# A change to a kernel

A Trainium2 kernel in Tile. Each change is traced through the code before it is run; then its result is given, and at the end why.

## The inputs

From the reference program:

~~~python
D_MODEL = 1024
BATCH = 1
SEQ = 512
DEPTH = 2
GRID_W = 64
CTX_LEN = 256
EPS = 1e-6
F32 = jnp.float32
W_SSM = 256
SSM_GROUP = 16
SSM_GROUPS = W_SSM // SSM_GROUP
SSM_STATE = 64
W_LRU = 256
LRU_BLOCKS = 8
LRU_BLOCK = W_LRU // LRU_BLOCKS
LRU_CONV = 4
LRU_PAD = (2, 1)
LRU_C = 8.0
DA_HEADS = 4
DA_HEAD = 32
DA_VDIM = 2 * DA_HEAD
W_DA = DA_HEADS * DA_VDIM
ROPE_BASE = 10000.0
Q_BLOCK = 128
LAMBDA_INIT_BASE = 0.8
LAMBDA_INIT_AMP = 0.6
LAMBDA_INIT_RATE = 0.3
GLA_HEADS = 4
GLA_DK = 32
GLA_DV = 64
W_GLA = GLA_HEADS * GLA_DV
GLA_RANK = 16
GLA_TAU = 16.0
GLA_CHUNK = 64
N_BRANCH = 4
W_BRANCH = 256
D_FF = 2816
FFN_CONV = 3
FFN_PAD = (1, 1)
IN_TOTAL = sum(s for _, s in IN_LAYOUT)
ALL_PIECES = tuple(n for n, _ in IN_LAYOUT)
CTX_STATE_PIECES = ('ssm_u', 'lru_x', 'da_k', 'da_v', 'gla_k', 'gla_v', 'gla_a')
kernel_name = 'hybrid_gated_s5_rglru_diffattn_gla_dit'
~~~

The reference program's inputs, by name, type and shape:

~~~text
x: float32 [1, 512, 1024]
c: float32 [1, 1024]
ctx: float32 [1, 256, 1024]
c_ctx: float32 [1024]
w_ada: float32 [2, 1024, 6144]
b_ada: float32 [2, 6144]
norm1_g: float32 [2, 1024]
norm2_g: float32 [2, 1024]
w_in: float32 [2, 1024, 6432]
ssm_lam_re: float32 [2, 2, 16, 64]
ssm_lam_im: float32 [2, 2, 16, 64]
ssm_log_step: float32 [2, 2, 16]
ssm_b_re: float32 [2, 2, 16, 64, 16]
ssm_b_im: float32 [2, 2, 16, 64, 16]
ssm_c_re: float32 [2, 2, 16, 16, 64]
ssm_c_im: float32 [2, 2, 16, 16, 64]
ssm_d: float32 [2, 256]
ssm_w_glu: float32 [2, 256, 256]
lru_conv_w: float32 [2, 4, 256]
lru_conv_b: float32 [2, 256]
lru_wr: float32 [2, 2, 8, 32, 32]
lru_br: float32 [2, 2, 256]
lru_wi: float32 [2, 2, 8, 32, 32]
lru_bi: float32 [2, 2, 256]
lru_lam: float32 [2, 2, 256]
da_q_norm: float32 [2, 32]
da_k_norm: float32 [2, 32]
da_lam: float32 [2, 4, 32]
da_out_norm: float32 [2, 64]
gla_wa2: float32 [2, 2, 16, 128]
gla_ba: float32 [2, 2, 128]
gla_out_norm: float32 [2, 64]
w_branch: float32 [2, 4, 256, 1024]
w_out: float32 [2, 1024, 1024]
w_up: float32 [2, 1024, 5632]
ffn_conv_w: float32 [2, 3, 2816]
ffn_conv_b: float32 [2, 2816]
w_down: float32 [2, 2816, 1024]
~~~

## The kernel

This version passes the check below. Parts that the changes do not touch are left out, as marked.

~~~python
import math
from contextlib import ExitStack, nullcontext
import concourse.bass as bass
import concourse.tile as tile
from concourse import mybir
from concourse._compat import with_exitstack
F32 = mybir.dt.float32
F32R = mybir.dt.float32r
I32 = mybir.dt.int32
AF = mybir.ActivationFunctionType
ALU = mybir.AluOpType
AX = mybir.AxisListType
PSUM = bass.MemoryType.PSUM
DRAM = bass.MemoryType.DRAM
P = 128
D = 1024
KT = 8
NLAT = 512
NCTX = 256
T = NLAT + NCTX
DEPTH = 2
DFF = 2816
FT = DFF // P
EPS = 1e-6
LRU_C = 8.0
DA_HEAD = 32
GLA_DK = 32
NCH = T // 8
LN2_HI = 0.693145751953125
LN2_LO = 1.42860676533018e-06
TWO_PI = (6.28125, 0.0019350051879882812, 3.019916e-07)
MAGIC = 12582912.0
MIXER_FIRST = 1000000
PREP_LAST = 2000
DA_AHEAD = 2
EARLY = 6
VEC = (('b_ada', 48), ('norm1', 8), ('norm2', 8), ('ffn_w', 66), ('ffn_b', 22),
       ('lru_cw', 8), ('lru_cb', 2), ('lru_br', 4), ('lru_bi', 4), ('lru_lam', 4),
       ('q_g', 1), ('k_g', 1), ('da_out', 1), ('gla_ba', 2), ('gla_out', 1), ('da_lam', 4),
       ('lam_re', 16), ('lam_im', 16), ('log_step', 16))
VOFF = {}
NV = 0
for _n, _s in VEC:
    VOFF[_n] = (NV, _s)
    NV += _s
ORDER = ('x', 'cT', 'w_ada', 'w_in', 'w_v', 'w_ga', 'w_branch', 'w_out', 'w_up', 'w_down', 'vec',
         's5_b', 's5_c', 's5_d', 'w_glu', 'lru_w', 'gla_wa2', 'consts', 'masks', 'rope', 'cmask')
CONST = (('ident', 128), ('ones', 1), ('bo32', 128), ('bo64', 128), ('eye16', 16), ('sel', 2), ('hm', 4))
COFF = {}
NC = 0
for _n, _s in CONST:
    COFF[_n] = (NC, _s)
    NC += _s
def f32(ap):
    return ap.bitcast(F32)
@with_exitstack
def backbone(ctx, tc, xT, cT, w_ada, w_in, w_v, w_ga, w_branch, w_out, w_up, w_down, vec,
             s5_b, s5_c, s5_d, w_glu, lru_w, gla_wa2, consts, masks, rope, cmask, out, dbg=None):
    nc = tc.nc
    dbg = dbg or {}
    cpool = ctx.enter_context(tc.tile_pool(name="const", bufs=1))
    hp = ctx.enter_context(tc.tile_pool(name="hp", bufs=1))
    wp = ctx.enter_context(tc.tile_pool(name="wp", bufs=3))
    gp_ = ctx.enter_context(tc.tile_pool(name="gp", bufs=25))
    sp = ctx.enter_context(tc.tile_pool(name="sp", bufs=3))
    dp = ctx.enter_context(tc.tile_pool(name="dp", bufs=1, space=DRAM))
    psum = ctx.enter_context(tc.tile_pool(name="psum", bufs=1, space=PSUM))
    def X(name):
        return gp_.tile([P, T], F32, tag="xa", name=name, bufs=8)
    def Y(name, dt=F32):
        return gp_.tile([P, T], dt, tag="y", name=name, bufs=4)
    def Z(name, shape=None, dt=F32):
        return gp_.tile(shape or [P, T], dt, tag="z", name=name, bufs=8)
    def G(name, shape=None, dt=F32):
        return gp_.tile(shape or [P, T], dt, tag="m", name=name, bufs=8)
    def H(name, shape=None, dt=F32):
        return gp_.tile(shape or [P, 512], dt, tag="h", name=name, bufs=6)
    def Q(name, shape=None, dt=F32):
        return gp_.tile(shape or [P, 256], dt, tag="q", name=name, bufs=5)
    def S(name, n, dt=F32, bufs=2):
        return sp.tile([P, n], dt, tag=name, name=name, bufs=bufs)
    def PF(name):
        return psum.tile([P, 512], F32, tag="f", name=name, bufs=3)
    def PS(name):
        return psum.tile([P, 512], F32, tag="s", name=name, bufs=2)
    def P3(name):
        return psum.tile([P, 3, 512], F32, tag="w", name=name, bufs=1)
    def dump(name, ap):
        if name in dbg:
            n = ap.shape[1] if name[1:2] in "hx" or name[0] in "h" else ap.shape[1]
            if "1_" in name and name[0] != "h":
                n = NLAT
            nc.sync.dma_start(dbg[name][:, :n], ap[:, :n])
    c_raw = cpool.tile([P, KT, 2], F32, name="c_raw")
    nc.sync.dma_start(c_raw, cT)
    vt = [cpool.tile([P, NV], F32, name=f"vec{l}") for l in range(DEPTH)]
    for l in range(DEPTH):
        nc.sync.dma_start(vt[l], vec[l])
    cst = cpool.tile([P, NC], F32, name="cst")
    nc.sync.dma_start(cst, consts)
    def C(n):
        o, s = COFF[n]
        return cst[:, o:o + s]
    msk = cpool.tile([P, 2, P], I32, name="msk")
    ident = C('ident')
    epsc = cpool.tile([P, 1], F32, name="epsc")
    nc.vector.memset(epsc, EPS)
    tiny = cpool.tile([P, 1], F32, name="tiny")
    nc.vector.memset(tiny, 1e-30)
    def V(l, name):
        o, n = VOFF[name]
        return vt[l][:, o:o + n]
    cs = cpool.tile([P, KT, 32], F32, name="cs")
    nc.vector.memset(cs, 0.0)
    csig = cpool.tile([P, KT, 2], F32, name="csig")
# ... lines 116 to 118 left out
    for l in range(DEPTH):
        t = cpool.tile([P, 3, 4], F32, name=f"lru_s{l}")
        nc.scalar.activation(t[:, 0, :], V(l, 'lru_lam'), AF.Abs)
        lru_s.append([t[:, i, :] for i in range(3)])
    for l in range(DEPTH):
        nc.scalar.activation(lru_s[l][0], lru_s[l][0], AF.Exp, scale=-1.0)
    for l in range(DEPTH):
        nc.scalar.activation(lru_s[l][0], lru_s[l][0], AF.Ln, bias=1.0)
    for l in range(DEPTH):
        hsc, hbr, hbi = lru_s[l]
        nc.vector.tensor_scalar_min(hbr, V(l, 'lru_lam'), 0.0)
# ... lines 130 to 133 left out
    LAT = (0, NLAT)
    CTX = (NLAT, T)
    last = [None]
    def load_raw(src, nk=KT, cols=P, tag="wraw"):
        t = wp.tile([P, nk, cols], F32, tag=tag, name="wraw", bufs=3)
        last[0] = nc.sync.dma_start(t, src).ins
        return t
    def after():
        return tc.issue_after(last[0])
    def load_split(src, nk=KT, cols=P):
        raw = load_raw(src, nk, cols)
        hi = wp.tile([P, nk, cols], F32R, tag="whi", name="whi", bufs=3)
        lo = wp.tile([P, nk, cols], F32R, tag="wlo", name="wlo", bufs=3)
        nc.scalar.copy(hi, raw)
        nc.vector.tensor_sub(lo, raw, f32(hi))
        return hi, lo
    def split(u, hi, lo, lo_t, hi_t, scale=None, eng=None):
        if scale is None:
            nc.scalar.copy(hi[:, lo_t:hi_t], u[:, lo_t:hi_t])
            nc.vector.tensor_sub(lo[:, lo_t:hi_t], u[:, lo_t:hi_t], f32(hi[:, lo_t:hi_t]))
        else:
            nc.scalar.activation(hi[:, lo_t:hi_t], u[:, lo_t:hi_t], AF.Copy, scale=scale)
            nc.vector.scalar_tensor_tensor(lo[:, lo_t:hi_t], u[:, lo_t:hi_t], scale, f32(hi[:, lo_t:hi_t]),
                                           op0=ALU.mult, op1=ALU.subtract)
    def proj(name, w, act, sg, use, c0=0, cut=None):
        whi, wlo = w
        n = len(act)
        for (a, b) in sg:
            ps = PF(name)
            step = cut or b - a
            for c in range(a, b, step):
                d = c + step
                for k in range(n):
                    hi, lo = act[k]
                    for (wt, x_, st, sp_) in ((whi, hi, k == 0, False), (whi, lo, False, False),
                                              (wlo, hi, False, k == n - 1)):
                        nc.tensor.matmul(ps[:, c - a:d - a], wt[:, k, c0:c0 + P], x_[:, c:d], start=st, stop=sp_)
            use(ps[:, 0:b - a], a, b)
    def proj_all(name, loads, act, parts, use, tail=2):
        n = len(loads)
        ws = {}
        for m in range(n - tail):
            w = load_split(*loads[m])
            proj(name, w, act, parts, lambda ps, a, b: use(m, ps, a, b))
        ws = [load_split(*loads[m]) for m in range(n - tail, n)]
        for pt in parts:
            for i, m in enumerate(range(n - tail, n)):
                proj(name, ws[i], act, [pt], lambda ps, a, b: use(m, ps, a, b))
    def proj_tok(l, which, h, name):
        vt_ = [Z(f"{name}{i}", [P, 3, 256]) for i in range(2)]
        w2 = [load_split(w_v[l, which][:, 4 * i:4 * i + 4, :], nk=4, cols=256) for i in range(2)]
        for tt in range(T // P):
            ps = PF("ps_v" + name)
            for k in range(KT):
                hi, lo = h[k]
                whi, wlo = w2[k // 4]
                for (a, wt, st, sp_) in ((hi, whi, k == 0, False), (lo, whi, False, False), (hi, wlo, False, k == KT - 1)):
                    nc.tensor.matmul(ps[:, 0:256], a[:, tt * P:(tt + 1) * P], wt[:, k % 4, :], start=st, stop=sp_)
            nc.scalar.copy(vt_[tt // 3][:, tt % 3, :], ps[:, 0:256])
        return vt_
    def mmf(name, terms, sg, use):
        for (a, b) in sg:
            ps = PS(name)
            for i, (lhsT, rhs) in enumerate(terms):
                nc.tensor.matmul(ps[:, 0:b - a], lhsT, rhs[:, a:b], start=i == 0, stop=i == len(terms) - 1)
            use(ps[:, 0:b - a], a, b)
    mods = [cpool.tile([P, 48, 2], F32, name=f"mod{l}") for l in range(DEPTH)]
    def ada(l, pairs, first=False):
        mod = mods[l]
        def close(pr, ps, sb, prev):
            if ps is None:
                ps = PF("ps_ac")
            for j in range(2):
                with tc.issue_after(prev) if prev is not None else nullcontext():
                    nc.tensor.matmul(ps[:, 2 * P + 2 * j:2 * P + 2 * j + 2], sb[:, j * P:(j + 1) * P], C('sel'),
                                     start=True, stop=True)
            b0 = pr // KT * 2 * KT + pr % KT
            b = slice(b0, b0 + KT + 1, KT)
            nc.vector.tensor_tensor(mod[:, b, :], ps[:, 2 * P:2 * P + 4].rearrange("p (a b) -> p a b", b=2),
                                    V(l, 'b_ada')[:, b].unsqueeze(2).broadcast_to([P, 2, 2]), op=ALU.add)
        pend = None
        for i, pr in enumerate(pairs):
            ps = PF("ps_ada")
            for j in range(2):
                raw = load_raw(w_ada[l, pr, j], nk=4, cols=2 * P, tag=("wraw", "whi", "wlo")[(2 * i + j) % 3] if first else "wraw")
                for g in range(4):
                    mi = nc.tensor.matmul(ps[32 * g:32 * g + 32, 0:2 * P], cs[:, 4 * j + g, :], raw[:, g, :],
                                          start=j == 0, stop=j == 1, tile_position=(0, 32 * g))
                if j == 0 and first:
                    yield mi.ins
            if first:
                sb = gp_.tile([P, 2 * P], F32, tag="gate", name="adas", bufs=2)
            else:
                sb = S("adas", 2 * P)
            nc.scalar.copy(sb, ps[:, 0:2 * P])
            if first:
                if pend is not None:
                    close(*pend, mi.ins)
                pend = (pr, ps, sb)
                yield mi.ins
            else:
                yield
                close(pr, ps, sb, None)
                yield
        if pend is not None:
            close(*pend, None)
    FIRST = range(KT)
    REST = range(KT, 3 * KT)
    def norm_mod(l, x, g, sh, sc, parts, marks=(None, None)):
        mod = mods[l]
        A = S("modA", 16)
        A3 = A.rearrange("p (k i) -> p k i", i=2)
        for k in range(KT):
            nc.vector.tensor_scalar(A3[:, k, :], mod[:, sc * KT + k, :], 1.0, g[:, k:k + 1], ALU.add, ALU.mult)
        res = []
        for k in range(KT):
            hi = hp.tile([P, T], F32R, tag=f"hh{k}", name="hi")
            lo = hp.tile([P, T], F32R, tag=f"hl{k}", name="lo")
            res.append((hi, lo))
        pn = P3("ps_n")
        acc = None
        for k in range(KT):
            sq = G("sq")
            for (a, b) in parts:
                nc.scalar.activation(sq[:, a:b], x[k][:, a:b], AF.Square)
                if acc is not None:
                    nc.vector.tensor_add(sq[:, a:b], acc[:, a:b], sq[:, a:b])
            acc = sq
            if k == KT - 1:
                warm = S("n_warm", 1)
                nc.scalar.activation(warm, sq[:, 0:1], AF.Sqrt)
        ms, rs, nw = S("n_ms", 6), S("n_rs", 6), S("n_nw", 6)
        pr = {}
        for i, (a, b) in enumerate(parts):
            t0, t1 = a // P, b // P
            pt = pn[:, 0, :] if i == 0 else PS("ps_n")
            for t in range(t0, t1):
                with tc.issue_after(marks[0]) if marks[0] is not None else nullcontext():
                    nc.tensor.matmul(pt[:, t:t + 1], acc[:, t * P:(t + 1) * P], C('ones'), start=True, stop=True)
            mv, rv, nv = ms[:, t0:t1], rs[:, t0:t1], nw[:, t0:t1]
            nc.vector.tensor_scalar(mv, pt[:, t0:t1], 1.0 / D, EPS, ALU.mult, ALU.add)
            nc.scalar.activation(rv, mv, AF.Sqrt)
            nc.vector.reciprocal(rv, rv)
            nc.vector.tensor_mul(nv, rv, rv)
            nc.vector.tensor_mul(nv, nv, mv)
            nc.vector.tensor_scalar(nv, nv, -0.5, 1.5, ALU.mult, ALU.add)
            nc.vector.tensor_mul(rv, rv, nv)
            pb = PS("ps_n") if i else None
            for t in range(t0, t1):
                pr[t] = (pb if i else pn[:, 1 + t // 4, :], (t - t0) % 4 * P)
                with tc.issue_after(marks[1]) if marks[1] is not None else nullcontext():
                    nc.tensor.matmul(pr[t][0][:, pr[t][1]:pr[t][1] + P], rs[:, t:t + 1].broadcast_to([P, P]), ident,
                                     start=True, stop=True)
        for (a, b) in parts:
            cuts = [(max(a, c), min(b, d), i) for i, (c, d) in enumerate((LAT, CTX)) if max(a, c) < min(b, d)]
            for k in range(KT):
                hi, lo = res[k]
                full = G("full")
                for (c, d, i) in cuts:
                    pb, o = pr[c // P]
                    nc.vector.tensor_mul(full[:, c:d], x[k][:, c:d], pb[:, o:o + d - c])
                    nc.scalar.activation(full[:, c:d], full[:, c:d], AF.Identity, scale=A3[:, k, i:i + 1],
                                         bias=mod[:, sh * KT + k, i:i + 1])
                nc.scalar.copy(hi[:, a:b], full[:, a:b])
                nc.vector.tensor_sub(lo[:, a:b], full[:, a:b], f32(hi[:, a:b]))
        return res
    def group_rstd(src, bo, n, sg, name):
        a, b = sg[0][0], sg[-1][1]
        sq = G(name + "sq")
        nc.scalar.activation(sq[:, a:b], src[:, a:b], AF.Square)
        r = G(name + "rs")
        def use(ps, a, b):
            nc.scalar.activation(r[:, a:b], ps, AF.Ln, bias=epsc, scale=1.0 / n)
        mmf(name + "ss", [(bo, sq)], sg, use)
        nc.scalar.activation(r[:, a:b], r[:, a:b], AF.Exp, scale=-0.5)
        return r
# ... lines 310 to 324 left out
    def cmul(o_re, o_im, a_re, a_im, b_re, b_im, t1, t2, neg_im=False):
        tt = nc.vector.tensor_tensor
        tt(t1, a_re, b_re, op=ALU.mult)
        tt(t2, a_im, b_im, op=ALU.mult)
        tt(o_re, t1, t2, op=ALU.subtract)
        tt(t1, a_re, b_im, op=ALU.mult)
        tt(t2, a_im, b_re, op=ALU.mult)
        tt(o_im, t1, t2, op=ALU.add)
    s5w = []
    for l in range(DEPTH):
        s5w.append(dict(
            win=dp.tile([2, 2, P, 8 * P], F32, name=f"s5win{l}"),
            wout=dp.tile([2, 2, P, 8 * P], F32, name=f"s5wout{l}"),
            k=dp.tile([2, P, 240], F32, name=f"s5k{l}"),
            ph=dp.tile([2, 2, P, 8 * NCH], F32, name=f"s5ph{l}"),
            r8=cpool.tile([P, 16], F32, name=f"s5r8{l}")))
    def first():
        return tc.high_priority(offset=MIXER_FIRST)
    def s5_prep(l):
        W = s5w[l]
# ... lines 345 to 367 left out
        pw = sp.tile([P, 2, 9, 16], F32, tag="p_pw", name="p_pw", bufs=1)
# ... lines 369 to 383 left out
        px = sp.tile([P, 2, 2, 16], F32, tag="p_px", name="p_px", bufs=1)
# ... lines 385 to 406 left out
        for d in range(2):
# ... lines 408 to 413 left out
            L = 1
            cur = 0
            while L < NCH:
# ... lines 417 to 422 left out
                if L < NCH:
                    o = 1 - cur
                    s8 = slice(d * 8, d * 8 + 8)
                    cmul(px[:, o, 0, s8], px[:, o, 1, s8], px[:, cur, 0, s8], px[:, cur, 1, s8],
                         px[:, cur, 0, s8], px[:, cur, 1, s8], t1[:, s8], t2[:, s8])
# ... lines 428 to 431 left out
        for hf in range(2):
            kps = []
            for d in range(2):
# ... lines 435 to 455 left out
                def pwb(ri, n, rev):
                    t = pw[:, ri, 0:n, o:o + 4]
                    t = t.rearrange("p k g -> p g k")
                    if rev:
                        t = t[:, :, ::-1]
                    return t
                for g in range(4):
# ... lines 463 to 468 left out
                    v.tensor_tensor(cli[:, g], cr, pi, op=ALU.mult)
                    v.tensor_tensor(u2[:, g], ci, pr, op=ALU.mult)
                    if g % 2:
                        yield
# ... lines 473 to 482 left out
                for g in range(4):
                    for ri, cl in ((0, clr), (1, cli)):
                      with first():
                        nc.tensor.matmul(kp[32 * g:32 * g + 32, 0:P], bd[:, ri, g, :],
                                         cl[:, g, k0:k0 + 8, :].rearrange("p k c -> p (k c)"),
# ... lines 488 to 495 left out
                for ri, bl, sgn in ((0, blr, ALU.subtract), (1, bli, ALU.add)):
                    for g in range(4):
                        pr = pwb(0, 8, d == 0)[:, g].unsqueeze(2).broadcast_to([P, 8, 16])
                        pi = pwb(1, 8, d == 0)[:, g].unsqueeze(2).broadcast_to([P, 8, 16])
                        b0 = bb[:, 0, g].unsqueeze(1).broadcast_to([P, 8, 16])
                        b1 = bb[:, 1, g].unsqueeze(1).broadcast_to([P, 8, 16])
                        v.tensor_tensor(bl[:, g], b0, pr if ri == 0 else pi, op=ALU.mult)
                        v.tensor_tensor(u1[:, g], b1, pi if ri == 0 else pr, op=ALU.mult)
                    v.tensor_tensor(bl, bl, u1, op=sgn)
                    yield
                    pt = P3("ps_bt")[:, 0, :]
                    for g in range(4):
                      with first():
                        nc.tensor.transpose(pt[:, g * P:(g + 1) * P], bl[:, g].rearrange("p k c -> p (k c)"), ident)
                    wt = H("wint")
# ... lines 511 to 519 left out
            mi = v.tensor_add(kt[:, 7, :], f3[:, 0, :], b3[:, 7, :])
            with tc.issue_after(mi.ins):
                v.tensor_tensor(dd, dd, C('eye16'), op=ALU.mult)
            v.tensor_add(kt[:, 7, :], kt[:, 7, :], dd)
            nc.gpsimd.dma_start(W['k'][hf], kt.rearrange("p k c -> p (k c)"))
            yield
    def s5_u(l, h, sg_all):
        ud = dp.tile([2, 8, 16, 8, NCH], F32, name=f"s5u{l}")
        for i in range(2):
            w = load_split(w_in[l, 0 * 2 + i])
            us = Z("us", [P, 8, NCH])
            def use(ps, a, b):
                nc.scalar.copy(us[:, :, a // 8:b // 8], ps.rearrange("p (j s) -> p s j", s=8))
            proj("ps_u", w, h, sg_all, use)
            nc.sync.dma_start(ud[i].rearrange("g c s j -> (g c) (s j)"), us.rearrange("p s j -> p (s j)"))
        return ud
    def s5_mix(l, ud, lat_only):
        W = s5w[l]
        e = NLAT if lat_only else T
        nj = e // 8
        U = [Z(f"U{i}", [P, 8, NCH]) for i in range(2)]
        for i in range(2):
            nc.sync.dma_start(U[i], ud[i].rearrange("g c s j -> (c s) g j"))
        yd = dp.tile([2, 8, 16, 2, 4, NCH], F32, name=f"s5y{l}")
        pieces = [[(slice(1, 33), slice(64, 96)), (slice(33, 96), slice(0, 63))],
                  [(slice(1, 96), slice(95, 0, -1))]]
        outs = [[(slice(0, 64), slice(32, 96)), (slice(64, 96), slice(0, 32))],
                [(slice(0, 96), slice(95, None, -1))]]
        v = nc.vector
        fl = lambda t: t.rearrange("p g n -> p (g n)")
        def pair(name):
            t = G(name, [P, 2, 4, NCH])
            return t, t[:, 0], t[:, 1]
# ... lines 553 to 592 left out
        def readout(hf, hs):
# ... lines 594 to 600 left out
            for g in range(4):
                tt_ = Q("toep", [P, 2, P])
                for g2 in range(2):
                    kv = W['k'][hf, g * 32 + g2 * 16:g * 32 + g2 * 16 + 16, 7 * 16:7 * 16 + P]
                    kv = bass.AP(kv.tensor, kv.offset, [kv.ap[0], (-16, 8), kv.ap[1]])
                    nc.sync.dma_start(tt_[:, g2, :], kv)
                toep.append(tt_)
            py = [PS("ps_y") for _ in range(2)]
            prev = [None, None]
            for g in range(4):
                for g2 in range(2):
                    gi = (hf * 4 + g) * 2 + g2
                    q = slice(64 * g2, 64 * g2 + 64)
                    pv = py[g2][:, g * NCH:(g + 1) * NCH]
                    with (tc.issue_after(prev[g2]) if prev[g2] is not None else nullcontext()):
                        for d in (1, 0):
                            for ri in range(2):
                                nc.tensor.matmul(pv, wo[d * 2 + ri][q, g * P:(g + 1) * P], hs[d][ri][q, g, :],
                                                 start=d == 1 and ri == 0, stop=False)
                        mi = nc.tensor.matmul(pv, toep[g][:, g2, :], U[gi // 8][:, gi % 8, :], start=False, stop=True)
                    prev[g2] = mi.ins
            ysb = G("ysb", [P, 2, 4, NCH])
            for g2 in range(2):
# ... lines 624 to 637 left out
            yf = G("yf", [P, 8, NCH])
            nc.sync.dma_start(yf[:, :, :nj], yd[i].rearrange("t c a g j -> (c a g) t j")[:, :, :nj])
            z = G("s5z")
            nc.scalar.activation(z[:, :e].rearrange("p (j t) -> p t j", t=8), yf[:, :, :nj], AF.Gelu_apprx_tanh)
            zs.append(z)
        wg = H("wglu", [P, 2, 256])
        nc.sync.dma_start(wg, w_glu[l])
        sg = [LAT] if lat_only else [LAT, CTX]
        res = []
        for m in range(2):
            t = G("s5t")
            def use(ps, a, b):
                nc.scalar.activation(t[:, a:b], ps, AF.Tanh, scale=0.5)
            mmf("ps_glu", [(wg[:, k, m * P:(m + 1) * P], zs[k]) for k in range(2)], sg, use)
            v.scalar_tensor_tensor(t[:, :e], t[:, :e], 1.0, zs[m][:, :e], op0=ALU.add, op1=ALU.mult)
            hi, lo = Y("yhi", dt=F32R), Y("ylo", dt=F32R)
            split(t, hi, lo, 0, e, scale=0.5)
            res.append((hi, lo))
            yield
        return res
    def lru_in(l, h, sg_all, sg):
        v = nc.vector
        e = sg[-1][1]
        cw, cb = V(l, 'lru_cw'), V(l, 'lru_cb')
        xcs, gys = [], []
        for i in range(2):
            w = load_split(w_in[l, 2 + i])
            xc = Z("xc")
            def use(ps, a, b):
                nc.scalar.activation(xc[:, a:b], ps, AF.Identity, scale=cw[:, i * 4 + 2:i * 4 + 3], bias=cb[:, i:i + 1])
                for k, off in ((0, -2), (1, -1), (3, 1)):
                    lo_, hi_ = max(a, a - off), min(b, b - off)
                    v.scalar_tensor_tensor(xc[:, lo_:hi_], ps[:, lo_ + off - a:hi_ + off - a],
                                           cw[:, i * 4 + k:i * 4 + k + 1], xc[:, lo_:hi_], op0=ALU.mult, op1=ALU.add)
            proj("ps_lx", w, h, sg_all, use)
            xcs.append(xc)
        for i in range(2):
            w = load_split(w_in[l, 4 + i])
            gy = Z("gy")
            proj("ps_ly", w, h, sg, lambda ps, a, b: nc.scalar.activation(gy[:, a:b], ps, AF.Gelu_apprx_tanh))
            gys.append(gy)
        return xcs, gys
    def lru_mix(l, xcs, gys, lat_only):
        v = nc.vector
        e = NLAT if lat_only else T
        hsc, hbr, hbi = lru_s[l]
        res = []
        for i in range(2):
            hsum = None
            for d in range(2):
                c = d * 2 + i
                wt = sp.tile([P, 2, P], F32, tag="lruw", name="lruw", bufs=2)
                nc.sync.dma_start(wt, lru_w[l, d, i])
                tr, ti, a, th = G("tr"), G("ti"), G("la"), G("lth")
                dst = (tr, ti)
                bb_ = (hbr, hbi)
                for j in range(2):
                    pw_ = PS("ps_ri")
                    nc.tensor.matmul(pw_, wt[:, j, :], xcs[i][:, 0:NLAT], start=True, stop=True)
                    nc.scalar.activation(dst[j][:, 0:NLAT], pw_, AF.Tanh, scale=0.5, bias=bb_[j][:, c:c + 1])
                pw_ = PS("ps_ri")
                for j in range(2):
                    nc.tensor.matmul(pw_[:, j * NCTX:(j + 1) * NCTX], wt[:, j, :], xcs[i][:, NLAT:T], start=True, stop=True)
                for j in range(2):
                    nc.scalar.activation(dst[j][:, NLAT:T], pw_[:, j * NCTX:(j + 1) * NCTX], AF.Tanh, scale=0.5,
                                         bias=bb_[j][:, c:c + 1])
                nc.scalar.activation(th, tr, AF.Tanh, scale=hsc[:, c:c + 1], bias=hsc[:, c:c + 1])
                nc.scalar.activation(a, tr, AF.Exp, scale=hsc[:, c:c + 1], bias=hsc[:, c:c + 1])
                nc.scalar.activation(tr, a, AF.Square)
                v.scalar_tensor_tensor(th, tr, 1.0, th, op0=ALU.add, op1=ALU.mult)
                nc.scalar.activation(th, th, AF.Sqrt, scale=-0.25, bias=tiny)
                v.scalar_tensor_tensor(ti, ti, 1.0, xcs[i], op0=ALU.add, op1=ALU.mult)
                v.tensor_mul(ti, ti, th)
                hh = G("lh")
                if d == 0:
                    v.tensor_tensor_scan(hh[:, NLAT:T], a[:, NLAT:T], ti[:, NLAT:T], 0.0, ALU.mult, ALU.add)
                    v.tensor_tensor_scan(hh[:, 0:NLAT], a[:, 0:NLAT], ti[:, 0:NLAT], hh[:, T - 1:T], ALU.mult, ALU.add)
                    hsum = hh
                else:
                    v.tensor_tensor_scan(hh[:, ::-1], a[:, ::-1], ti[:, ::-1], 0.0, ALU.mult, ALU.add)
                    v.tensor_add(hsum[:, :e], hsum[:, :e], hh[:, :e])
                yield
            v.tensor_mul(hsum[:, :e], hsum[:, :e], gys[i][:, :e])
            hi, lo = Y("yhi", dt=F32R), Y("ylo", dt=F32R)
            split(hsum, hi, lo, 0, e)
            res.append((hi, lo))
            yield
        return res
    def da_qk(l, h, i, sg_all, sg):
        qk = []
        for which, base, s_ in (("q", 6, sg), ("k", 8, sg_all)):
            w = load_split(w_in[l, base + i])
            z = Z("dz" + which)
            proj("ps_" + which, w, h, s_, lambda ps, a, b: nc.scalar.copy(z[:, a:b], ps))
            qk.append(z)
        return qk
    def da_prep(l, i, qk, sg, qgs, rp):
        v = nc.vector
        stk = []
        for which, z, s_, gain in (("q", qk[0], sg, qgs), ("k", qk[1], [LAT, CTX], V(l, 'k_g'))):
# ... lines 738 to 748 left out
            dd = dp.tile([4, 2, 32, T], F32, name=f"dstk{l}{i}{which}")
# ... lines 750 to 753 left out
    def da_stack(stk, hh, sg):
# ... lines 755 to 769 left out
        return res
    def da_mix(l, qks, vt_, lat_only):
        v = nc.vector
        e = NLAT if lat_only else T
        sg = [LAT] if lat_only else [LAT, CTX]
        lam_init = 0.8 - 0.6 * math.exp(-0.3 * l)
        lp = V(l, 'da_lam')
        pr = S("d_pr", 2)
        v.tensor_mul(pr[:32], lp[:32].rearrange("p (a b) -> p a b", b=2)[:, :, 0],
                     lp[:32].rearrange("p (a b) -> p a b", b=2)[:, :, 1])
        pl = PS("ps_lam")
        nc.tensor.matmul(pl[:, 0:2], C('ones')[:32].broadcast_to([32, P]), pr[:32], start=True, stop=True)
        le = S("d_le", 2)
        nc.scalar.copy(le, pl[:, 0:2])
# ... lines 784 to 822 left out
        def values(hd, qt, k0, l2, ps_):
# ... lines 824 to 830 left out
            for (t0, t1) in (((0, 4), (4, 6)) if k0 == 0 else ((4, 6),)):
# ... lines 832 to 836 left out
                for kt in range(t0, t1):
                    wT[kt] = w_[:, (kt - t0) * P:(kt - t0 + 1) * P]
            rows = slice(64 * (hd % 2), 64 * (hd % 2) + 64)
            po = PS("ps_o")
            for kt in range(k0 // P, 6):
# ... lines 842 to 845 left out
        def finish():
            nonlocal o
            if pend[0][1] == 0 and pend[0][0] % 2 == 0:
                o = G("do")
            values(*pend[0])
            if pend[0][1] == e // P - 1 and pend[0][0] % 2 == 1:
                res.append(da_out(l, o, og, e, sg))
            del pend[0]
# ... lines 854 to 863 left out
    def da_out(l, o, og, e, sg):
        r = group_rstd(o, C('bo64'), 64, sg, "do")
        nc.vector.scalar_tensor_tensor(o[:, :e], o[:, :e], og, r[:, :e], op0=ALU.mult, op1=ALU.mult)
        hi, lo = Y("yhi", dt=F32R), Y("ylo", dt=F32R)
        split(o, hi, lo, 0, e)
        return hi, lo
    def gla_in(l, h, sg_all, sg):
        e = sg[-1][1]
        ga = Z("ga")
        w = load_raw(w_ga[l], cols=32)
        for (a, b) in sg_all:
            ps = PF("ps_ga")
            for k in range(KT):
                hi, lo = h[k]
                g = k % 4
                q = slice(32 * g, 32 * g + 32)
                for x_, st, sp_ in ((hi, k < 4, False), (lo, False, k >= 4)):
                    nc.tensor.matmul(ps[q, 0:b - a], w[:, k, :], f32(x_)[:, a:b], start=st, stop=sp_, tile_position=(0, 32 * g))
            nc.scalar.copy(ga[:, a:b], ps[:, 0:b - a])
        w = load_split(w_in[l, 12])
        q = Z("gq")
        proj("ps_gq", w, h, sg, lambda ps, a, b: nc.scalar.activation(q[:, a:b], ps, AF.Copy, scale=GLA_DK ** -0.5))
        w = load_split(w_in[l, 13])
        k = Z("gk")
        proj("ps_gk", w, h, sg_all, lambda ps, a, b: nc.scalar.copy(k[:, a:b], ps))
        vt_ = proj_tok(l, 1, h, "gv")
        sgs = []
        for i in range(2):
            w = load_split(w_in[l, 16 + i])
            t = Z("gsg")
            def use(ps, a, b):
                nc.scalar.activation(t[:, a:b], ps, AF.Tanh, scale=0.5)
                nc.vector.scalar_tensor_tensor(t[:, a:b], t[:, a:b], 1.0, ps, op0=ALU.add, op1=ALU.mult)
            proj("ps_gg", w, h, sg, use)
            sgs.append(t)
        return ga, q, k, vt_, sgs
    def gla_mix(l, ga, q, k, vt_, sgs, lat_only):
        v = nc.vector
        e = NLAT if lat_only else T
        sg = [LAT] if lat_only else [LAT, CTX]
        wa = Q("g_wa", [P, 2, P])
# ... lines 905 to 912 left out
            def use(ps, a, b):
                nc.scalar.activation(t[:, a:b], ps, AF.Abs, bias=ba[:, d:d + 1])
                v.tensor_scalar(m[:, a:b], ps, ba[:, d:d + 1], 0.0, ALU.add, ALU.min)
# ... lines 916 to 965 left out
        def scores(tt):
            As = []
            for d in range(2):
# ... lines 969 to 975 left out
                A = H("gA")
# ... lines 977 to 990 left out
        def values(tt, A, sb_):
            po = PS("ps_go")
            prev = None
            for pr_ in range(2):
                for cc in range(2):
                    oc = pr_ * P + cc * 64
                    c = tt * 2 + cc
                    with (tc.issue_after(prev) if prev is not None else nullcontext()):
                        for d in range(2):
                            nc.tensor.matmul(po[:, oc:oc + 64],
                                             sb_[d][:, cc, 2 * pr_:2 * pr_ + 2, :].rearrange("p h v -> p (h v)"),
                                             dirs[d][0][:, c * 64:c * 64 + 64], start=d == 0, stop=False)
                        for hh in range(2):
                            h = 2 * pr_ + hh
                            mi = nc.tensor.matmul(po[64 * hh:64 * hh + 64, oc:oc + 64],
                                                  vt_[tt // 3][:, tt % 3, 64 * h:64 * h + 64],
                                                  A[:, h * P + cc * 64:h * P + cc * 64 + 64], start=False, stop=True)
                    prev = mi.ins
            for i in range(2):
                nc.scalar.copy(o[i][:, tt * P:(tt + 1) * P], po[:, i * P:(i + 1) * P])
        pend = None
        for tt in range(e // P):
            nxt = scores(tt)
            if pend is not None:
                values(*pend)
            pend = nxt
            yield
        values(*pend)
# ... lines 1019 to 1027 left out
        return res
    def drain(gen):
        while True:
            try:
                next(gen)
            except StopIteration as s:
                return s.value
    def chain(*gens):
        for g in gens:
            yield from g
    def zipgen(main, fill, n):
        for _ in main:
            for _ in range(n):
                next(fill, None)
            yield
    def weave(main, fill, n=1, flush=True):
        val = None
        while True:
            try:
                next(main)
            except StopIteration as st:
                val = st.value
                break
            for _ in range(n):
                next(fill, None)
        if flush:
            for _ in fill:
                pass
        return val
    def gate(l, b, m, h, sg, t):
        w = load_split(w_in[l, 18 + b * 8 + m])
        proj("ps_g", w, h, sg, lambda ps, a, b: nc.scalar.activation(t[:, a:b], ps, AF.Tanh, scale=0.5))
        return t
    def merge_branch(l, b, h, y, acc, sg, first, gates=()):
        v = nc.vector
        wb = None
        for m in range(KT):
# ... lines 1065 to 1068 left out
            else:
                t = gate(l, b, m, h, sg, gp_.tile([P, T], F32, tag="gate", name="gate", bufs=2))
            if first:
                acc.append(X("acc"))
            def use(ps, a, b):
                dst = acc[m] if first else t
                v.scalar_tensor_tensor(dst[:, a:b], t[:, a:b], 1.0, ps, op0=ALU.add, op1=ALU.mult)
                if not first:
                    v.tensor_add(acc[m][:, a:b], acc[m][:, a:b], t[:, a:b])
            proj("ps_p", wb, y, sg, use, c0=(m % 4) * P)
            yield
    def out_proj(l, acc, x, sg, parts):
        e = sg[-1][1]
        hs = []
        for k in range(KT):
            hi = hp.tile([P, T], F32R, tag=f"hh{k}", name="hi")
            lo = hp.tile([P, T], F32R, tag=f"hl{k}", name="lo")
            split(acc[k], hi, lo, 0, e, scale=0.5)
            hs.append((hi, lo))
        def use(m, ps, a, b):
            i = 0 if a < NLAT else 1
            nc.vector.scalar_tensor_tensor(x[m][:, a:b], ps, mods[l][:, 2 * KT + m, i:i + 1], x[m][:, a:b],
                                           op0=ALU.mult, op1=ALU.add)
        proj_all("ps_wo", [(w_out[l, m],) for m in range(KT)], hs, parts, use)
    def ffn(l, h, x, sg, side):
        e = sg[-1][1]
        v = nc.vector
        groups = [(0, 6), (6, 12), (12, 17), (17, 22)]
        cw, cb = V(l, 'ffn_w'), V(l, 'ffn_b')
        for (f0, f1) in groups:
            us = []
            for f in range(f0, f1):
                wg = load_split(w_up[l, f, 1])
                y = Y("fy")
                def use(ps, a, b):
                    n = b - a
                    nc.scalar.activation(y[:, a:b], ps, AF.Identity, scale=cw[:, f * 3 + 1:f * 3 + 2], bias=cb[:, f:f + 1])
                    v.scalar_tensor_tensor(y[:, a + 1:b], ps[:, 0:n - 1], cw[:, f * 3:f * 3 + 1],
                                           y[:, a + 1:b], op0=ALU.mult, op1=ALU.add)
                    v.scalar_tensor_tensor(y[:, a:b - 1], ps[:, 1:n], cw[:, f * 3 + 2:f * 3 + 3],
                                           y[:, a:b - 1], op0=ALU.mult, op1=ALU.add)
                proj("ps_fg", wg, h, sg, use, cut=256 if f == 0 else None)
                nc.scalar.activation(y[:, :e], y[:, :e], AF.Gelu_apprx_tanh)
                wa = load_split(w_up[l, f, 0])
                proj("ps_fa", wa, h, sg, lambda ps, a, b: v.tensor_mul(y[:, a:b], ps, y[:, a:b]))
                hi, lo = Z("uhi", dt=F32R), G("ulo", dt=F32R)
                split(y, hi, lo, 0, e)
                us.append((hi, lo))
                side()
            def use(m, ps, a, b):
                i = 0 if a < NLAT else 1
                v.scalar_tensor_tensor(x[m][:, a:b], ps, mods[l][:, 5 * KT + m, i:i + 1], x[m][:, a:b],
                                       op0=ALU.mult, op1=ALU.add)
            proj_all("ps_fd", [(w_down[l, m][:, f0:f1, :], f1 - f0) for m in range(KT)], us, sg, use,
                     2 if f1 == FT else 0)
    def mixer(gen):
        with tc.high_priority(offset=MIXER_FIRST):
            return drain(gen)
    x = [X(f"x{k}") for k in range(KT)]
    for k in range(KT):
        nc.sync.dma_start(x[k], xT[k])
    nc.sync.dma_start(msk, masks)
    prep = s5_prep(0)
    next(prep)
    marks = list(ada(0, FIRST, True))
    sg_all = [LAT, CTX]
    for l in range(DEPTH):
        lat_only = l == DEPTH - 1
        sg = [LAT] if lat_only else sg_all
        if l == 0:
            h = norm_mod(l, x, V(l, 'norm1'), 0, 1, [(0, T)], (marks[3], marks[5]))
        else:
            with first():
                h = norm_mod(l, x, V(l, 'norm1'), 0, 1, sg_all)
        for k in range(KT):
            dump(f"h{l}_{k}", f32(h[k][0]))
        if l == 0:
            xd = xT
        else:
            xd = dp.tile([KT, P, T], F32, name="x_spill")
            for k in range(KT):
                nc.gpsimd.dma_start(xd[k][:, :NLAT], x[k][:, :NLAT])
        if l == 0:
            with tc.high_priority(offset=-PREP_LAST):
                drain(prep)
        rest = ada(l, REST)
        acc = []
        li = lru_in(l, h, sg_all, sg)
        yl = mixer(lru_mix(l, *li, lat_only))
        ud = s5_u(l, h, sg_all)
        gi = gla_in(l, h, sg_all, sg)
        yg = mixer(gla_mix(l, *gi, lat_only))
        ys = mixer(s5_mix(l, ud, lat_only))
        drain(zipgen(merge_branch(l, 1, h, yl, acc, sg, True), rest, 1))
        qk0 = da_qk(l, h, 0, sg_all, sg)
        dv = proj_tok(l, 0, h, "dv")
        qk1 = da_qk(l, h, 1, sg_all, sg)
        yd_ = mixer(da_mix(l, (qk0, qk1), dv, lat_only))
        drain(zipgen(merge_branch(l, 3, h, yg, acc, sg, False), rest, 1))
        drain(zipgen(merge_branch(l, 0, h, ys, acc, sg, False), rest, 1))
        early = [gate(l, 2, m, h, sg, H("gate")) for m in range(EARLY if lat_only else 0)]
        drain(zipgen(merge_branch(l, 2, h, yd_, acc, sg, False, early), rest, 1))
        drain(rest)
        for nm, yy in (("yb", yl), ("yd", yg), ("yc", yd_), ("ya", ys)):
            for i in range(2):
                dump(f"{nm}{l}_{i}", f32(yy[i][0]))
        e = sg[-1][1]
        x = [X(f"x{k}") for k in range(KT)]
        with after():
            for k in range(KT):
                nc.sync.dma_start(x[k][:, :e], xd[k][:, :e])
        parts = [(0, 256), (256, NLAT)] if lat_only else sg_all
        out_proj(l, acc, x, sg, parts)
        for k in range(KT):
            dump(f"xm{l}_{k}", x[k])
        with first():
            h = norm_mod(l, x, V(l, 'norm2'), 3, 4, parts)
        if l + 1 < DEPTH:
            nxt = ada(l + 1, FIRST)
            side = lambda: next(nxt, None)
            with tc.high_priority(offset=-PREP_LAST):
                drain(s5_prep(l + 1))
        else:
            side = lambda: None
        ffn(l, h, x, sg, side)
        for k in range(KT):
            dump(f"xo{l}_{k}", x[k])
    for k in range(KT):
        nc.sync.dma_start(out[k], x[k][:, :NLAT])
OUT_SHAPE = (KT, P, NLAT)
def constants():
    import numpy as np
    f = np.float32
    c = {}
    c['ident'] = np.eye(P, dtype=f)
    c['ones'] = np.ones((P, 1), f)
    i = np.arange(P)
    c['bo32'] = (i[:, None] // 32 == i[None] // 32).astype(f)
    c['bo64'] = (i[:, None] // 64 == i[None] // 64).astype(f)
    row = np.repeat(np.arange(NLAT // 64), 64).astype(f)
    col = np.tile(np.arange(64), NLAT // 64).astype(f)
    inv = (1.0 / (10000.0 ** (np.arange(0, 16, 2, dtype=f) / f(16)))).astype(f)
    dd = i % 32
    ang = np.where((dd < 16)[:, None], row[None] * inv[dd % 8][:, None], col[None] * inv[dd % 8][:, None]).astype(f)
    cosn = np.cos(ang).astype(f)
    sinn = (np.sin(ang) * np.where(dd % 16 < 8, -1.0, 1.0)[:, None]).astype(f)
    t = np.arange(T)
    cm = np.broadcast_to((t % 64 != 0).astype(f), (P, T))
    c['eye16'] = (i[:, None] % 16 == np.arange(16)[None]).astype(f)
    c['sel'] = (i[:, None] % 32 == np.arange(2)[None]).astype(f)
    c['hm'] = (i[:, None] // 32 == np.arange(4)[None]).astype(f)
    cc = np.concatenate([c[n] for n, _ in CONST], axis=1)
    j, q = i[:, None], i[None]
    same = j // 64 == q // 64
    m = np.stack([same & (j <= q), same & (j >= q)], axis=1).astype(np.int32)
    return cc, m, np.stack([cosn, sinn]), cm
def pack(inp):
    import numpy as np
    g = {k: np.asarray(v) for k, v in inp.items()}
    L = DEPTH
    A = {}
    tok = np.concatenate([g['x'][0], g['ctx'][0]], axis=0)
    A['xT'] = tok.T.reshape(KT, P, T)
    A['cT'] = np.stack([g['c'][0], g['c_ctx']], axis=-1).reshape(KT, P, 2).transpose(1, 0, 2)
    def blk(w, cols=P):
        _, K, Cc = w.shape
        return w.reshape(L, K // P, P, Cc // cols, cols).transpose(0, 3, 2, 1, 4)
    A['w_ada'] = g['w_ada'].reshape(L, 2, 4, P, 3, 2, KT, P).transpose(0, 4, 6, 1, 3, 2, 5, 7).reshape(L, 24, 2, P, 4, 2 * P)
    wi = g['w_in']
    f = np.arange(256).reshape(2, 8, 16)
    py = f.reshape(2, 4, 2, 16).transpose(0, 3, 2, 1).reshape(-1)
    A['w_in'] = blk(np.concatenate([wi[:, :, :2304], wi[:, :, 2336:]], axis=2))
    A['w_v'] = np.stack([blk(wi[:, :, 1280:1536], 256)[:, 0], blk(wi[:, :, 1792:2048], 256)[:, 0]], axis=1)
    A['w_ga'] = blk(wi[:, :, 2304:2336], 32)[:, 0]
    wb = g['w_branch'].copy()
    wb[:, 0] = wb[:, 0][:, py]
    A['w_branch'] = wb.reshape(L, 4, 2, P, 2, 512).transpose(0, 1, 4, 3, 2, 5)
    A['w_out'] = blk(g['w_out'])
    A['w_up'] = g['w_up'].reshape(L, KT, P, 2, FT, P).transpose(0, 4, 3, 2, 1, 5)
    A['w_down'] = blk(g['w_down'])
    def fm(v):
        return v.reshape(L, -1, P).transpose(0, 2, 1)
    def rep(v):
        return np.tile(v, (1, P // v.shape[1]))[:, :, None]
    def s5v(v):
        return v.reshape(L, 2, 8, P).transpose(0, 3, 1, 2).reshape(L, P, 16)
    lam4 = np.zeros((L, P, 4), np.float32)
    lam4[:, :32] = g['da_lam'].transpose(0, 2, 1)
    parts = {
        'b_ada': fm(g['b_ada']), 'norm1': fm(g['norm1_g']), 'norm2': fm(g['norm2_g']),
        'ffn_w': g['ffn_conv_w'].transpose(0, 2, 1).reshape(L, FT, P, 3).transpose(0, 2, 1, 3).reshape(L, P, 66),
        'ffn_b': fm(g['ffn_conv_b']),
        'lru_cw': g['lru_conv_w'].transpose(0, 2, 1).reshape(L, 2, P, 4).transpose(0, 2, 1, 3).reshape(L, P, 8),
        'lru_cb': fm(g['lru_conv_b']), 'lru_br': fm(g['lru_br'].reshape(L, -1)),
        'lru_bi': fm(g['lru_bi'].reshape(L, -1)), 'lru_lam': fm(g['lru_lam'].reshape(L, -1)),
        'q_g': rep(g['da_q_norm']), 'k_g': rep(g['da_k_norm']), 'da_out': rep(g['da_out_norm']),
        'gla_ba': g['gla_ba'].transpose(0, 2, 1), 'gla_out': rep(g['gla_out_norm']), 'da_lam': lam4,
# ... lines 1266 to 1269 left out
    def s5m(re, im):
        z = np.stack([re, im], axis=2)
        z = z.reshape(L, 2, 2, 2, 4, 2, 64, 16)
        return z.transpose(0, 1, 3, 5, 6, 2, 4, 7).reshape(L, 2, 2, P, 2, 4, 16)
    A['s5_b'] = s5m(g['ssm_b_re'], g['ssm_b_im'])
    A['s5_c'] = s5m(g['ssm_c_re'].transpose(0, 1, 2, 4, 3), g['ssm_c_im'].transpose(0, 1, 2, 4, 3))
    d = g['ssm_d'].reshape(L, 8, 2, 1, 16)
    A['s5_d'] = np.broadcast_to(d, (L, 8, 2, 16, 16)).reshape(L, 2, P, 16).transpose(0, 2, 1, 3)
    A['w_glu'] = g['ssm_w_glu'][:, py][:, :, py].reshape(L, 2, P, 256).transpose(0, 2, 1, 3)
    lw = np.zeros((L, 2, 2, P, 2, P), np.float32)
    for t, nm in enumerate(('lru_wr', 'lru_wi')):
# ... lines 1281 to 1283 left out
    A['lru_w'] = lw
    wa = np.zeros((L, 32, 2, P), np.float32)
    for dd in range(2):
        wa[:, 16 * dd:16 * dd + 16, dd] = g['gla_wa2'][:, dd]
    A['gla_wa2'] = np.tile(wa, (1, 4, 1, 1))
    A['consts'], A['masks'], A['rope'], A['cmask'] = constants()
    return {k: np.ascontiguousarray(v) for k, v in A.items()}
def kernel(**inputs):
# ... lines 1292 to 1299 left out
    for name, a in packed.items():
        arrays[f"in_{name}_dram"] = a
        args.append(nc.dram_tensor(f"in_{name}_dram", a.shape, _mybir.dt.from_np(a.dtype), kind="ExternalInput").ap())
    o = nc.dram_tensor("out_0_dram", OUT_SHAPE, F32, kind="ExternalOutput").ap()
    with _tile.TileContext(nc, schedule_with_timeline_sim=True) as tc:
        backbone(tc, *args, o)
    r = _run(nc, [arrays], core_ids=[0])
    got = r.results[0]["out_0_dram"]
    return _np.ascontiguousarray(got.reshape(D, NLAT).T).reshape(1, NLAT, D)
~~~

## The check

Each version is built for the chip and then run in the instruction-level simulator with its race detector on. The run must end, and the outputs must be finite and agree with the reference within bounds. A version can fail by a data race, a semaphore race, a deadlock, NaN or inf, wrong values, a read of memory that it has not written, or a refusal by the build. The simulator fills memory that was never written with NaN and refuses most reads of bytes that still belong to an earlier tile. Tile gives a tile its slot at its first write; tiles of one tag take their slots in the order in which the code first writes them, while other ready work may be reordered; a deadlock over slots is found when the kernel is built.

## Change 1, to the kernel above

~~~diff
--- before.py
+++ after.py
@@ -34,10 +34,14 @@
 PREP_LAST = 2000
 DA_AHEAD = 2
 EARLY = 6
+FILL1 = 4
+FILL2 = 1
 VEC = (('b_ada', 48), ('norm1', 8), ('norm2', 8), ('ffn_w', 66), ('ffn_b', 22),
        ('lru_cw', 8), ('lru_cb', 2), ('lru_br', 4), ('lru_bi', 4), ('lru_lam', 4),
        ('q_g', 1), ('k_g', 1), ('da_out', 1), ('gla_ba', 2), ('gla_out', 1), ('da_lam', 4),
        ('lam_re', 16), ('lam_im', 16), ('log_step', 16))
+PAIRS = ([(k, KT + k) for k in range(KT)] + [(2 * KT + k, 2 * KT + k + 1) for k in range(0, KT, 2)]
+         + [(3 * KT + k, 4 * KT + k) for k in range(KT)] + [(5 * KT + k, 5 * KT + k + 1) for k in range(0, KT, 2)])
 VOFF = {}
 NV = 0
 for _n, _s in VEC:
@@ -207,8 +211,8 @@
                 with tc.issue_after(prev) if prev is not None else nullcontext():
                     nc.tensor.matmul(ps[:, 2 * P + 2 * j:2 * P + 2 * j + 2], sb[:, j * P:(j + 1) * P], C('sel'),
                                      start=True, stop=True)
-            b0 = pr // KT * 2 * KT + pr % KT
-            b = slice(b0, b0 + KT + 1, KT)
+            b0, b1 = PAIRS[pr]
+            b = slice(b0, b1 + 1, b1 - b0)
             nc.vector.tensor_tensor(mod[:, b, :], ps[:, 2 * P:2 * P + 4].rearrange("p (a b) -> p a b", b=2),
                                     V(l, 'b_ada')[:, b].unsqueeze(2).broadcast_to([P, 2, 2]), op=ALU.add)
         pend = None
@@ -238,7 +242,8 @@
         if pend is not None:
             close(*pend, None)
     FIRST = range(KT)
-    REST = range(KT, 3 * KT)
+    REST = range(KT, 20)
+    LAST = range(20, 24)
     def norm_mod(l, x, g, sh, sc, parts, marks=(None, None)):
         mod = mods[l]
         A = S("modA", 16)
@@ -1153,6 +1158,9 @@
                 drain(prep)
         rest = ada(l, REST)
         acc = []
+        if l > 0:
+            for _ in range(FILL1):
+                next(rest)
         li = lru_in(l, h, sg_all, sg)
         yl = mixer(lru_mix(l, *li, lat_only))
         ud = s5_u(l, h, sg_all)
@@ -1183,14 +1191,14 @@
             dump(f"xm{l}_{k}", x[k])
         with first():
             h = norm_mod(l, x, V(l, 'norm2'), 3, 4, parts)
+        nxt = chain(ada(l, LAST), *([ada(l + 1, FIRST)] if l + 1 < DEPTH else []))
+        for _ in range(FILL2):
+            next(nxt)
         if l + 1 < DEPTH:
-            nxt = ada(l + 1, FIRST)
-            side = lambda: next(nxt, None)
             with tc.high_priority(offset=-PREP_LAST):
                 drain(s5_prep(l + 1))
-        else:
-            side = lambda: None
-        ffn(l, h, x, sg, side)
+        ffn(l, h, x, sg, lambda: next(nxt, None))
+        drain(nxt)
         for k in range(KT):
             dump(f"xo{l}_{k}", x[k])
     for k in range(KT):
@@ -1233,7 +1241,8 @@
     def blk(w, cols=P):
         _, K, Cc = w.shape
         return w.reshape(L, K // P, P, Cc // cols, cols).transpose(0, 3, 2, 1, 4)
-    A['w_ada'] = g['w_ada'].reshape(L, 2, 4, P, 3, 2, KT, P).transpose(0, 4, 6, 1, 3, 2, 5, 7).reshape(L, 24, 2, P, 4, 2 * P)
+    wa = g['w_ada'].reshape(L, 2, 4, P, 6 * KT, P)[:, :, :, :, np.array(PAIRS).reshape(-1)].reshape(L, 2, 4, P, 24, 2, P)
+    A['w_ada'] = wa.transpose(0, 4, 1, 3, 2, 5, 6).reshape(L, 24, 2, P, 4, 2 * P)
     wi = g['w_in']
     f = np.arange(256).reshape(2, 8, 16)
     py = f.reshape(2, 4, 2, 16).transpose(0, 3, 2, 1).reshape(-1)
~~~

### Trace

1. The diff, hunk by hunk.
 - Constants: `FILL1 = 4` and `FILL2 = 1`.
 - `PAIRS`: 24 pairs of 128-column blocks of the modulation.
 - `close` in `ada`: the block slice `b` comes from `PAIRS[pr]`. It touches `mod[:, b, :]` and `V(l, 'b_ada')[:, b]`.
 - `REST = range(KT, 20)` and `LAST = range(20, 24)` replace `range(KT, 3 * KT)`.
 - Layer loop: for `l > 0`, four `next(rest)` calls run before `lru_in`. They use tags `wraw`, `f` and `adas`.
 - After the second `norm_mod`: `nxt` chains `ada(l, LAST)` with `ada(l + 1, FIRST)`. `FILL2` steps run first, `side` in `ffn` takes the others, and `drain(nxt)` follows `ffn`.
 - `pack`: `w_ada` is gathered by `PAIRS`.

2. Contents of `PAIRS`. With KT = 8, entries 0 to 7 are (k, 8+k), from (0, 8) to (7, 15). Entries 8 to 11 are (16,17), (18,19), (20,21), (22,23). Entries 12 to 19 run from (24, 32) to (31, 39). Entries 20 to 23 are (40,41), (42,43), (44,45), (46,47). All 48 blocks occur once.

3. Is the new slice legal and two long? `b = slice(b0, b1 + 1, b1 - b0)` gives slice(0, 9, 8) for pair 0, naming blocks 0 and 8. For pair 8 it gives slice(16, 18, 1), naming 16 and 17. For pair 23 it gives slice(46, 48, 1), naming 46 and 47, inside the 48. The operand stays [P, 2, 2], with one PSUM input and SBUF operands on VectorE. It closes by the shapes.

4. Does the packed weight match? The reshape (L, 2, 4, P, 48, P) is indexed on axis 4 by 48 values, then becomes (L, 2, 4, P, 24, 2, P). `transpose(0, 4, 1, 3, 2, 5, 6)` yields (L, 24, 2, P, 4, 2, P), flattened to (L, 24, 2, P, 4, 256). The kernel loads `w_ada[l, pr, j]` as [P, 4, 256], where contraction block 4*j+g pairs with `cs[:, 4 * j + g, :]`. Columns 0 to 127 are the first block of the pair and 128 to 255 the second, as `sb[:, j * P:(j + 1) * P]` in `close` expects. The later reuse of the name `wa` rebinds it to another array and does not alter `A['w_ada']`. This place is sound.

5. Who reads which section of `mod`? The first norm uses sections 0 and 1 (blocks 0 to 15), `out_proj` reads `2 * KT + m` (16 to 23), the second norm reads sections 3 and 4 (24 to 39), and `ffn` reads `5 * KT + m` (40 to 47). FIRST writes 0 to 15, REST writes 16 to 39, LAST writes 40 to 47.

6. Is REST complete before `out_proj`? A pair outside `first` yields twice: once after the copy to `sb`, once after `close`. REST has 12 pairs, hence 24 yields. The four merges offer 8 steps each, and `drain(rest)` stands before `out_proj` in any case. In layer 1 the four early `next(rest)` calls run pairs 8 and 9 through their closes and leave no pair open. Blocks 16 to 39 are written before either read.

7. Do the early `next(rest)` calls add a slot cycle? After four steps both `ps_ada` tiles have had their last matmul and VectorE read traced, so neither holds an `f` slot for later code. `wraw` loads are consumed by their own matmuls. No later instruction is needed to release them.

8. Is LAST complete before `ffn` reads it? The lines in order are `for _ in range(FILL2): next(nxt)`, then `ffn(l, h, x, sg, lambda: next(nxt, None))`. In `ffn`, `side()` stands at the end of each `f` trip, and `proj_all("ps_fd", ...)` follows the trips of one group. The first group is (0, 6).
 - FILL2, next 1: pair 20 loads, multiplies and copies.
 - f = 0, next 2: `close` of pair 20 writes blocks 40 and 41.
 - f = 1, next 3: pair 21 multiplies.
 - f = 2, next 4: `close` writes 42 and 43.
 - f = 3, next 5: pair 22 multiplies.
 - f = 4, next 6: `close` writes 44 and 45.
 - f = 5, next 7: pair 23 multiplies, copies to `sb` and yields before `close`.
 The group then ends with seven steps taken, and the eighth would be the close of pair 23.

9. What does the down projection read at that point? For the first group `tail` is 0, so `proj_all` runs m = 0 to 7, and `use` executes `v.scalar_tensor_tensor(x[m][:, a:b], ps, mods[l][:, 5 * KT + m, i:i + 1], x[m][:, a:b], ...)`. For m = 0 to 5 the blocks are 40 to 45, all written. For m = 6 the block is 46 and for m = 7 it is 47. Their only writer is `close` of pair 23, traced at the first `side()` of group (6, 12), after these reads.

10. Can another line have filled those bytes? `mods` is a `cpool` tile, one per layer, with no memset in the printed lines. Every `close` writes only the two blocks of its own pair. Sections 0 to 4 live in other columns. The omitted parts lie outside `ada`, and the passing code took section 5 from `ada` too: its REST reached pair 23, which was then blocks 39 and 47, and was drained before `ffn`.

11. Can the scheduler repair the order? Dependencies follow the order in which the code issues accesses. With the read first, the later write becomes a write after a read and is held behind it. Priorities do not turn it round. So the read meets unwritten bytes on every schedule, already in layer 0.

12. Consequence. The scalar operand for m = 6 and 7 is [P, 1] of SBUF that nothing wrote, filled with NaN by the simulator. It multiplies `ps` and is added into `x[6]` and `x[7]`, so NaN would spread from there into layer 1 and the output. Both index i = 0 and i = 1 are affected in layer 0.

13. Does layer 1 repeat it? There `nxt` is only LAST, again with one step plus six, so blocks 46 and 47 of `mods[1]` are read before writing as well. In layer 0 the chain has 8 + 16 = 24 yields, of which 23 are taken by the end of `ffn`, and `drain(nxt)` completes the FIRST of layer 1 before its norm. That part closes.

14. Does the open pair 23 block the `f` slots during `proj_all`? Its `ps_ada` stays live until `close`, leaving two of the three slots for the down projection, whose tiles are freed by their own VectorE reads. An open pair across four `PF` tiles of one trip exists in the passing version too, and two free slots suffice. No cycle follows from the printed lines.

15. Forecast. The slice, the packing, REST and the slots hold. The certain fault is the first group's read of blocks 46 and 47 of `mods[0]`, and again of `mods[1]`, one generator step before their writer. The reading of never-written memory is met first, and NaN in the stream would be its visible effect, so the version is expected to fail by that read, with NaN as the alternative label.

Verdict before the run: it reads memory that it has not written, or goes out of bounds (chance of passing: 3 in 100).

### Result

The version read memory that it had not written, or went out of bounds.

~~~text
RuntimeError: Attempt to read data for sbuf tensor mod0_111 (id: 17) accessed memory that's uninitialized
~~~

## Trying a fix

Steps 8 and 9 found this fault. `mod0_111` is the tile named `mod0`, hence `mods[0]`, whose blocks 46 and 47 have no writer yet. The repair must supply the eighth generator step before the first group's `proj_all`; `FILL2 = 2` supplies it for both layers.

~~~diff
--- before.py
+++ after.py
@@ -36,5 +36,5 @@
 EARLY = 6
 FILL1 = 4
-FILL2 = 1
+FILL2 = 2
 VEC = (('b_ada', 48), ('norm1', 8), ('norm2', 8), ('ffn_w', 66), ('ffn_b', 22),
        ('lru_cw', 8), ('lru_cb', 2), ('lru_br', 4), ('lru_bi', 4), ('lru_lam', 4),
~~~

Two steps before `ffn` and six `side()` calls make eight, so the close of pair 23 is issued at f = 5, before the down projection reads blocks 46 and 47. In layer 0, 2 + 22 steps cover all 24 yields. The earlier closes shift the order of `f` and `adas` tiles, but each pair closes whole. The remaining risk is a fault elsewhere, such as in the early layer 1 steps, that this read hid. Chance of passing: 90 in 100.

The patched version passed the check.

The run confirms that eight steps before the first down projection are enough in both layers, and that no later fault stood behind the read; the patched version was not run on a chip. It cures the order: pair 23 closes at f = 5, with no step to spare. One more step is issued ahead of `ffn`; the rest of the change stays. A different first group or `FILL2` would need the count again.

## Why change 1 failed

The rule is that bytes need a writer issued before their reader, since dependencies follow the order in which the code issues accesses. The check's text forbids a read of unwritten memory; the step count comes from the code. Before the change `drain(rest)` finished section 5 ahead of `out_proj`, so no count mattered. A chip would be harmed (not run): leftover bytes would scale the first group's down projection for two row blocks.

The trace in hindsight. Step 8 decided it, counting seven generator steps where eight were needed; step 9 tied the gap to blocks 46 and 47. The failing run settles that no earlier fault stops it before this read, and that layer 0 is where it is met. The NaN spread of step 12 was never reached. Step 13's second fault, the same read in layer 1, is closed in the patched version, whose count there is also 2 + 6 = 8. Step 6 counted eight yields per `merge_branch`, partly left out, but rested on `drain(rest)`. Step 11 argued from how dependencies are recorded, and both runs agree with it. The slot conclusions of steps 7 and 14 fit the pass, though no run tested them alone.

To carry over. When work is moved into a generator stepped inside the consumer's own loop, count the steps up to each consumer, with the yield that separates compute from the final write, and compare with the steps that the last write it needs takes.
